# A change to a kernel

A Trainium2 kernel in raw Bass. Each change is traced through the code before it is run; then its result is given, and at the end why.

## The inputs

From the reference program:

~~~python
D_MODEL = 1024
BATCH = 1
SEQ = 256
DEPTH = 2
D_MIX = D_MODEL
GROUP_W = D_MIX // 4
ROPE_THETA = 500000.0
NORM_EPS = 1e-6
Q_BLOCK = 128
NEG = -1e30
FORCE = 1e4
F32 = jnp.float32
MLA_HEADS = 4
MLA_NOPE = 64
MLA_ROPE = 32
MLA_V = GROUP_W // MLA_HEADS
MLA_Q_RANK = 192
MLA_KV_RANK = 128
NSA_HEADS = 4
NSA_HD = GROUP_W // NSA_HEADS
NSA_ROT = NSA_HD // 4
CMP_STRIDE = 16
CMP_LEN = 2 * CMP_STRIDE
SEL_LEN = 64
SEL_TOPN = 16
WINDOW = 512
LRU_W = GROUP_W
LRU_BLOCKS = 4
LRU_BW = LRU_W // LRU_BLOCKS
LRU_C = 8.0
CONV_W = 4
SSD_HEADS = 4
SSD_HD = GROUP_W // SSD_HEADS
SSD_GROUPS = 2
SSD_STATE = 128
SSD_CHUNK = 128
SSD_DI = SSD_HEADS * SSD_HD
SSD_XBC = SSD_DI + 2 * SSD_GROUPS * SSD_STATE
MLA_COLS = MLA_Q_RANK + MLA_KV_RANK + MLA_ROPE
NSA_COLS = NSA_HEADS * NSA_HD + 6 * NSA_HD + 3 * NSA_HEADS
LRU_COLS = 2 * LRU_W
SSD_COLS = SSD_DI + SSD_XBC + SSD_HEADS
IN_COLS = MLA_COLS + NSA_COLS + LRU_COLS + SSD_COLS
D_FF = 3584
N_EXPERTS = 8
TOP_K = 2
~~~

The reference program's inputs, by name, type and shape:

~~~text
x: float32 [1, 256, 1024]
positions: int32 [256]
norm_mix: float32 [2, 1024]
w_in: float32 [2, 1024, 2544]
mla_q_norm: float32 [2, 192]
mla_w_uq: float32 [2, 192, 384]
mla_kv_norm: float32 [2, 128]
mla_w_ukv: float32 [2, 128, 512]
nsa_cmp_pe: float32 [2, 2, 32, 64]
nsa_w_cmp: float32 [2, 2, 2048, 64]
lru_conv_w: float32 [2, 4, 256]
lru_conv_b: float32 [2, 256]
lru_w_gate: float32 [2, 2, 4, 64, 64]
lru_b_gate: float32 [2, 2, 256]
lru_lambda: float32 [2, 256]
ssd_conv_w: float32 [2, 4, 768]
ssd_conv_b: float32 [2, 768]
ssd_dt_bias: float32 [2, 4]
ssd_a_log: float32 [2, 4]
ssd_d: float32 [2, 4]
group_norm: float32 [2, 4, 256]
w_out: float32 [2, 1024, 1024]
norm_ffn: float32 [2, 1024]
ffn_w_gate: float32 [1, 1024, 3584]
ffn_w_up: float32 [1, 1024, 3584]
ffn_w_down: float32 [1, 3584, 1024]
moe_router: float32 [1, 1024, 8]
moe_w_gate: float32 [1, 8, 1024, 3584]
moe_w_up: float32 [1, 8, 1024, 3584]
moe_w_down: float32 [1, 8, 3584, 1024]
norm_final: float32 [1024]
~~~

## The kernel

This version passes the check below. Parts that the changes do not touch are left out, as marked.

~~~python
from contextlib import ExitStack
import numpy as np
import concourse.bass as bass
from concourse import mybir
F32 = mybir.dt.float32
F32R = mybir.dt.float32r
I32 = mybir.dt.int32
U32 = mybir.dt.uint32
ALU = mybir.AluOpType
ACT = mybir.ActivationFunctionType
AX = mybir.AxisListType
P = 128
# ... lines 13 to 15 left out
MLA_H, NOPE, ROPE, QR, KVR = 4, 64, 32, 192, 128
QK = NOPE + ROPE
HD, NROT, NH = 64, 16, 4
CSTRIDE, CLEN = 16, 32
SSD_H, SSD_G = 4, 2
GW = 256
RING = 7
SLOT = 2048
FC = 512
SPLIT = 3
RW = 64
W_OUT_ORDER = (0, 3, 2, 1)
def trunk(nc, x, positions, norm_mix, w_in, mla_q_norm, mla_w_uq, mla_kv_norm, mla_w_ukv, nsa_cmp_pe,
# ... lines 29 to 32 left out
    S = x.shape[1]
    L = norm_mix.shape[0]
    TB = S // P
# ... lines 36 to 39 left out
    NE = moe_w_gate.shape[1]
    NC = S // CSTRIDE - 1
    O_NSA = QR + KVR + ROPE
# ... lines 43 to 51 left out
    UT = O_LRU + SSD_H
# ... lines 53 to 59 left out
    with ctx:
        def sb(name, shape, dt=F32):
            return ctx.enter_context(nc.sbuf_tensor(name, shape, dt))
        def sem(name):
            return ctx.enter_context(nc.semaphore(name))
        ring = sb("ring", [P, RING, SLOT])
        ident = sb("ident", [P, P])
# ... lines 67 to 83 left out
        ssd_par = sb("ssd_par", [P, L, 3, SSD_H])
        neg_a = sb("neg_a", [P, L, SSD_H])
# ... lines 86 to 108 left out
        def take(*shape):
            n = int(np.prod(shape))
            at = used[0]
            used[0] += n
            assert used[0] <= WORK, used
            v = work[:, at:at + n]
            if len(shape) > 1:
                names = " ".join("abcd"[:len(shape)])
                v = v.rearrange(f"p ({names}) -> p {names}", **dict(zip("bcd", shape[1:])))
            return v
# ... lines 119 to 145 left out
        utok = take(TB, UT)
        assert used[0] <= split_at
        def at(start, *shape):
            used[0] = start
            return take(*shape)
        mix_bufs = []
        for l in range(L):
            i0 = (BASE_MIX[l] + 7) % SPLIT
            b1, b2 = (split_at + SLOT * i for i in (i0, SPLIT + i0))
            b3, b4, b5, b6 = (split_at + SLOT * (SPLIT * j + (i0 + i) % SPLIT) for j in range(2) for i in (1, 2))
            mix_bufs.append((
# ... lines 157 to 163 stand in the diff
        junk = take(2, 256)
        vtok_at = used[0]
        cqn = take(TB, QR)
        ckvn = take(TB, KVR)
        vtok = at(vtok_at, TB, MLA_H, HD + 1)
        used[0] = vtok_at + TB * (QR + KVR)
        rt = take(4, TB * 4 * 16)
        gates = take(TB, 3 * NH)
        dts = take(6, TB, SSD_H)
        ot = take(GW)
        assert used[0] <= in_scratch
        used[0] = in_scratch
        prob = take(2, 4, S)
        probT = take(2, 8 * P)
        def prob_of(n):
            br, tb = AJ[n]
            if br == "cmp":
                return prob[:, n % 2, 0, 0:P].rearrange("p (h k) -> p h k", h=4)[:, :, 0:NC]
            return prob[:, n % 2, :, 0:(tb + 1) * P]
        assert used[0] <= dense_end
        used[0] = dense_end
        zs = take(TB, GW)
# ... lines 186 to 226 left out
        sel = take(TB, NE)
# ... lines 228 to 243 left out
        banks = [ctx.enter_context(nc.psum_tensor(f"bank{i}", [P, 512], F32)) for i in range(8)]
# ... lines 245 to 250 left out
        for_dve, dve_took = sem("for_dve"), sem("dve_took")
        for_act, act_took = sem("for_act"), sem("act_took")
        lam_args, lam_logs, half_b_ready = sem("lam_args"), sem("lam_logs"), sem("half_b_ready")
        rope_args, trig_ready = sem("rope_args"), sem("trig_ready")
        ms_ready, rstd_ready = sem("ms_ready"), sem("rstd_ready")
        hn_ready, proj_done = sem("hn_ready"), sem("proj_done")
        yT_hi_ready, yT_lo_ready = sem("yT_hi_ready"), sem("yT_lo_ready")
# ... lines 258 to 263 stand in the diff
        ym_ready = sem("ym_ready")
        o_ready, yn_ready, yT_ready = sem("o_ready"), sem("yn_ready"), sem("yT_ready")
        lru_conv, ssd_conv = sem("lru_conv"), sem("ssd_conv")
        lru_vec, lru_act, ssd_vec, ssd_act = sem("lru_vec"), sem("lru_act"), sem("ssd_vec"), sem("ssd_act")
        hi_ready, lo_ready, units_used = sem("hi_ready"), sem("lo_ready"), sem("units_used")
        hT_hi_ready, ident_ready = sem("hT_hi_ready"), sem("ident_ready")
# ... lines 270 to 306 left out
        AJ = [(br, tb) for br in ("mla", "sel", "win", "cmp") for tb in range(TB)]
        KV0 = O_NSA + NH * HD
# ... lines 309 to 314 left out
        AT = {key: 2 * i for i, key in enumerate(FFN_ORDER)}
# ... lines 316 to 327 left out
        mark = {}
        block = ctx.enter_context(nc.Block())
        @block.tensor
        def _(pe):
            gave = [0, 0]
            def bank(who):
                k = gave[who]
                gave[who] += 1
                if k >= 4:
                    pe.wait_ge((dve_took, act_took)[who], k - 3)
                elif who == 1 and k == 3:
                    pe.wait_ge(par_taken, 1)
                return banks[4 * who + k % 4]
            given = [0, 0]
            def give(mm, who):
                given[who] += 1
                s = (for_dve, for_act)[who]
                filled_by[who].append((s, given[who]))
                mm.then_inc(s, 1)
# ... lines 347 to 391 left out
            def ffn(n, base, x_hi, x_lo, u0, s0, more=None, first=False):
                def project(bank0, c, h, at):
                    if first and bank0 == 0 and c == 0:
                        pe.wait_ge(x0_lo, h + 1)
                    for low in (False, True):
                        w = parts_of(u0, base, at, low).rearrange("p (k n) -> p k n", k=4)
                        for i in range(n):
                            for k in range(4):
                                t = slice(i * P, (i + 1) * P)
                                if n == TB and bank0 == 0 and c == 0 and i == 0 and k % 2 == 0 and not low:
                                    pe.wait_ge(dve_took, mark["raw", 1] + 2 * h + k // 2 + 1)
# ... lines 403 to 458 left out
            for l in range(L):
# ... lines 460 to 462 left out
                (qtok, kcat, xb, xbc, qT, kT, nqT, kswT, kcT, ckv, nacs, cvals, cin, xtok, xdt, dec1, kvT2,
                 dec0) = mix_bufs[l]
                def by_token(p, n, first):
                    b = [bank(1), bank(1)]
                    for h in range(2):
                        for low in (False, True):
                            w = parts_of(p, p, h, low).rearrange("p (k n) -> p k n", k=4)
                            for tb in range(TB):
                                t = slice(tb * P, (tb + 1) * P)
                                for k in range(4):
                                    if first and tb == 0 and k % 2 == 0 and not low:
                                        pe.wait_ge(dve_took, mark["raw", 2 * l] + 2 * h + k // 2 + 1)
                                    mm = products3(b[tb][:, 0:n], hT_hi[:, 4 * h + k, t], hT_lo[:, 4 * h + k, t],
                                                   w[:, k, 0:n], h == 0 and k == 0, h == 1 and k == 3, low)
                                if h == 1 and low and tb == 0:
                                    give(mm, 1)
                        mm.then_inc(units_used, 1)
                    filled_by[1].append((units_used, p + 2))
                def by_channel(p, who, z=False, between=None):
                    b = [bank(who) for _ in range(4)]
                    for h in range(2):
                        if h == 1 and between is not None:
                            between()
                        for low in (False, True):
                            w = parts_of(p, p, h, low).rearrange("p (k n) -> p k n", k=4)
                            for i in range(4):
                                for k in range(4):
                                    start, stop = h == 0 and k == 0, h == 1 and k == 3
                                    if z and i >= 2:
                                        t = slice((i - 2) * P, (i - 1) * P)
# ... lines 493 to 500 left out
                                if h == 1 and low and i < 3:
                                    give(mm, who)
                        mm.then_inc(units_used, 1)
                    filled_by[who].append((units_used, p + 2))
                def turn_latents():
                    pe.wait_ge(cn_ready, l + 1)
                    b = bank(0)
                    for i in range(2):
                        for tb in range(TB):
                            mm = pe.transpose(b[0:96, (2 * i + tb) * P:(2 * i + tb + 1) * P],
                                              cqn[:, tb, i * 96:(i + 1) * 96], ident[:, :])
                    give(mm, 0)
                    b = bank(0)
                    for tb in range(TB):
                        mm = pe.transpose(b[:, tb * P:(tb + 1) * P], ckvn[:, tb, :], ident[:, :])
                    give(mm, 0)
                    mark["latT", l] = gave[0]
                def up_project():
                    pe.wait_ge(dve_took, mark["latT", l])
                    pe.wait_ge(mixw_in, 96 * (l + 1))
                    for tb in range(TB):
                        b = bank(1)
# ... lines 523 to 525 left out
                        give(mm, 1)
                        b = bank(1)
                        give(pe.matmul(b[:, :], ckvT[:, tb * P:(tb + 1) * P], w_ukv[:, :], start=True, stop=True), 1)
                    mark["qkv", l] = gave[1]
                by_token(p, UA, True)
                by_token(p + 2, UB + SSD_H, False)
                mark["u", l] = gave[1]
                pe.wait_ge(rdiag_ready, l + 1)
                b = bank(1)
                for tb in range(TB):
                    mm = pe.matmul(b[:, tb * P:(tb + 1) * P], ones[:, :], rdiag[:, tb, :], start=True, stop=True)
                give(mm, 1)
                mark["rrow", l] = gave[1]
                by_channel(p + 4, 0)
                by_channel(p + 6, 1, between=turn_latents)
                mark["D", l] = gave[1]
# ... lines 542 to 555 stand in the diff
                        v = utok[:, tb, KV0 + c * HD:KV0 + (c + 1) * HD]
                        t = slice(c * S + tb * P, c * S + (tb + 1) * P)
                        pe.transpose(b[0:HD, t], v, ident[:, :])
                        mm = pe.matmul(b[HD:P, t], v, ident[:, :], start=True, stop=True)
                give(mm, 1)
                b = bank(1)
                for i in range(2):
                    for tb in range(TB):
                        mm = pe.transpose(b[0:HD, i * S + tb * P:i * S + (tb + 1) * P],
                                          utok[:, tb, KV0 + (2 + 2 * i) * HD:KV0 + (3 + 2 * i) * HD], ident[:, :])
                give(mm, 1)
                mark["nsa", l] = gave[1]
                pe.wait_ge(qk_roped, l + 1)
                for src in (qtok, kcat):
                    for hp in range(2):
                        b = bank(1)
                        for i in range(2):
                            for tb in range(TB):
                                mm = pe.transpose(b[0:QK, (2 * i + tb) * P:(2 * i + tb + 1) * P],
                                                  src[:, tb, 2 * hp + i, :], ident[:, :])
                        give(mm, 1)
                pe.wait_ge(act_took, gave[1])
                def keep_busy(b, times):
                    for _ in range(times):
                        pe.matmul(b[:, 0:2 * P], ident[:, :], cbias[:, :], start=True, stop=True)
                def scores(n):
                    br, tb = AJ[n]
                    t0, t1 = tb * P, (tb + 1) * P
# ... lines 584 to 589 stand in the diff
                        if n == 7:
# ... lines 591 to 600 stand in the diff
                def turn_probs(n):
                    br, tb = AJ[n]
                    pe.wait_ge(exp_ready, 8 * l + n + 1)
                    nb = 1 if br == "cmp" else tb + 1
                    if br == "cmp":
                        pe.wait_ge(masked, 2 * l + tb + 1)
                    for g in range(nb):
                        b = bank(1)
                        if br == "cmp":
                            give(pe.transpose(b[:, 0:P], prob[:, n % 2, 0, 0:P], ident[:, :]), 1)
                            continue
                        for i in range(4):
                            h, kb = divmod(4 * g + i, nb)
                            mm = pe.transpose(b[:, i * P:(i + 1) * P],
                                              prob[:, n % 2, h, kb * P:(kb + 1) * P], ident[:, :])
                        give(mm, 1)
                    mark["probT", l, n] = gave[1]
                def products(n):
                    br, tb = AJ[n]
                    if br == "cmp":
                        pe.wait_ge(dve_took, mark["cmp", l])
                    if n == 0:
                        b_cmp = bank(0)
                        pe.wait_ge(sum_cols, 3 * l + 1)
                    if br in ("sel", "win"):
                        pe.wait_ge(sum_cols, 3 * l + 3)
                    b = bank(0)
                    if n == 0:
                        compress(b_cmp)
                    if n == 6:
                        keep_busy(b, 3)
                    pe.wait_ge(act_took, mark["probT", l, n])
                    nb = tb + 1
                    if br == "cmp":
                        mm = pe.matmul(b[:, 0:GW], probT[:, n % 2, 0:P], cvals.rearrange("p h d -> p (h d)"),
                                       start=True, stop=True)
                        nb = 0
                    for h in range(4):
                        for kb in range(nb):
                            i = h * nb + kb
                            v = {"mla": vtok[:, kb, h, :],
                                 "sel": utok[:, kb, KV0 + 3 * HD:KV0 + 4 * HD + 1],
                                 "win": utok[:, kb, KV0 + 5 * HD:KV0 + 6 * HD + 1]}[br]
                            mm = pe.matmul(b[:, h * (HD + 1):(h + 1) * (HD + 1)], probT[:, n % 2, i * P:(i + 1) * P], v,
                                           start=(kb == 0), stop=(kb == nb - 1))
                    give(mm, 0)
                    mark["pv", l, n] = gave[0]
                def compress(b):
                    pe.wait_ge(cin_ready, l + 1)
                    for c in range(2):
                        for j in range(CLEN // 2):
                            mm = pe.matmul(b[0:NC, c * HD:(c + 1) * HD], cin[:, j, c, :], w_cmp[:, j, c * HD:(c + 1) * HD],
                                           start=(j == 0), stop=(j == CLEN // 2 - 1))
                    give(mm, 0)
                    mark["ckv", l] = given[0]
                def turn_keys():
                    pe.wait_ge(dve_took, mark["ckv", l])
                    b = bank(0)
                    pe.transpose(b[0:HD, 0:NC], ckv[0:NC, 0:HD], ident[0:NC, 0:NC])
                    pe.wait_ge(spread_ready, 1)
                    give(pe.matmul(b[:, HD:2 * HD], spread[0:NC, :, :].rearrange("p h k -> p (h k)"),
                                   ckv[0:NC, HD:2 * HD], start=True, stop=True), 0)
                    mark["cmp", l] = gave[0]
                def lru_gates():
                    pe.wait_ge(lru_conv, l + 1)
                    pe.wait_ge(misc_in, 16 * N_MISC)
                    for g in range(2):
                        b = bank(1)
                        for i in range(2):
                            mm = pe.matmul(b[:, i * S:(i + 1) * S], lru_w[:, l, g, i, :], xb[:, i, :], start=True,
                                           stop=True)
                        give(mm, 1)
                    mark["lgate", l] = gave[1]
                def ssd_sums():
                    b = bank(0)
                    pe.wait_ge(ssd_act, 3 * l + 2)
                    for tb in range(TB):
                        for i in range(2):
                            mm = pe.transpose(b[:, tb * GW + i * P:tb * GW + (i + 1) * P],
                                              xbc[:, i, tb * P:(tb + 1) * P], ident[:, :])
                    give(mm, 0)
# ... lines 682 to 705 left out
                def ssd_products():
                    pe.wait_ge(dve_took, mark["cb", l])
# ... lines 708 to 735 left out
                def project_output(i):
                    if i == 0:
                        pe.wait_ge(act_took, gave[1])
# ... lines 739 to 782 left out
                pe.wait_ge(act_took, gave[1])
                if l > 0:
                    pe.wait_ge(dve_took, gave[0])
# ... lines 786 to 897 left out
        def _(sp):
# ... lines 899 to 976 left out
            for half in range(2):
                cols = slice(half * 512, (half + 1) * 512)
# ... lines 979 to 982 left out
        def _(pool):
# ... lines 984 to 998 left out
            link(pool.memset(ident[:, :], 0.0))
            pool.affine_select(out=ident[:, :], in_=ident[:, :], compare_op=ALU.not_equal, fill=1.0, base=0,
# ... lines 1001 to 1021 left out
            for tb in range(TB):
                for m, fill in ((cmask, 0.0), (cmbias, NEG)):
                    link(pool.affine_select(out=m[:, tb, :], in_=m[:, tb, :], compare_op=ALU.is_ge, fill=fill,
                                            base=tb * P - (CLEN - 1), pattern=[[-CSTRIDE, NC]],
# ... lines 1026 to 1030 left out
            def roots(n, i=0, last=True):
                c0 = 4 * sets[0] + i
                sets[0] += last
                sets[1] += n
                pool.wait_ge(ms_ready, sets[1])
                link(pool.tensor_scalar(stat[:, c0:c0 + n], stat[:, c0:c0 + n], EPS, None, ALU.add))
# ... lines 1037 to 1042 stand in the diff
                    for i, src in enumerate((ssd_dt_bias, ssd_a_log, ssd_d)):
                        pool.dma_start(ssd_par[:, :, i, :], src[:, :].partition_broadcast(P)).then_inc(misc_in, 16)
                    pool.wait_ge(lru_w_zero, 1)
                    for odd in range(2):
                        o = odd * 64
                        pool.dma_start(lru_w[o:o + 64, :, :, :, o:o + 64].rearrange("i l g k j -> i (l g k) j"),
# ... lines 1049 to 1054 left out
                        .then_inc(late_in, 16)
                    pool.dma_start(gfin[:, :], norm_final[:].partition_broadcast(P)).then_inc(late_in, 16)
                roots(4)
                pool.wait_ge(*filled_by[0][mark["latT", l] - 1])
                pool.memset(vtok[:, :, :, HD:HD + 1], 1.0).then_inc(sum_cols, 1)
                pool.wait_ge(gate_th, l + 1)
# ... lines 1061 to 1066 stand in the diff
                if l == 0:
                    pool.wait_ge(*filled_by[0][mark["cmp", 0] - 1])
                    mixer_weights(1)
                roots(1, 0, False)
                roots(1, 1)
            for tb in range(TB):
# ... lines 1073 to 1099 left out
        def _(act):
# ... lines 1101 to 1106 left out
            def filled():
                b = banks[4 + took[0] % 4]
                act.wait_ge(*filled_by[1][took[0]])
                took[0] += 1
                return b
# ... lines 1112 to 1122 left out
            def split(p, dmas=1, n=512):
# ... lines 1124 to 1128 left out
                act.activation(dst[:, :, 0:n], slot_k(p)[:, :, 0:n], ACT.Copy).then_inc(hi_ready, 1)
            def split_turned(norm, groups=range(4)):
                l, which = divmod(norm, 2)
                c0 = PR["ffn" if which else "mix"]
                for g in groups:
                    n = mark["raw", norm] + g
                    act.wait_ge(*filled_by[0][n])
                    for k in range(2):
                        hi = act.activation(hT_hi[:, 2 * g + k, :], banks[n % 4][:, k * S:(k + 1) * S], ACT.Copy,
                                            scale=par[:, l, c0 + 2 * g + k:c0 + 2 * g + k + 1])
                    hi.then_inc(hT_hi_ready, 1)
            def ffn(n, base, u0, s0, fill0, filled0, ahead, more=None):
                landed = [0] * RING
                def split(at):
# ... lines 1143 to 1148 left out
                    act.activation(w_hi[:, (base + at) % SPLIT, :], ring[:, i, :], ACT.Copy).then_inc(hi_ready, 1)
                def turned(c):
                    for i in range(n):
                        v = (c * n + i) % 2
                        act.wait_ge(hidT_done, s0 + (c * n + i + 1))
                        act.activation(hidT_hi[:, v, :], banks[2 + v][:, :], ACT.Copy).then_inc(hidT_hi_ready, 1)
# ... lines 1155 to 1179 left out
            for l in range(L):
                p = BASE_MIX[l]
                (qtok, kcat, xb, xbc, qT, kT, nqT, kswT, kcT, ckv, nacs, cvals, cin, xtok, xdt, dec1, kvT2,
                 dec0) = mix_bufs[l]
                if l == 0:
                    act.wait_ge(dve_took, 1)
# ... lines 1186 to 1198 left out
                split(p + 2, 2, UB + SSD_H)
# ... lines 1200 to 1207 left out
                for unit, n in ((0, UA), (1, UB + SSD_H)):
                    split(p + 3 + 2 * unit, 1 if unit else 2, 512 if unit else UB + SSD_H)
                    split(p + 4 + 2 * unit)
                    for tb in range(TB):
                        b = filled()
                        act.activation(utok[:, tb, unit * UA:unit * UA + n], b[:, 0:n], ACT.Copy,
                                       scale=rstd[:, 20 * l + tb:20 * l + tb + 1])\
                            .then_inc(act_took, 1)
                b = filled()
                act.activation(rrow[:, :], b[:, 0:S], ACT.Copy).then_inc(act_took, 1)
                act.wait_ge(act_took, took[0])
                for tb in range(TB):
                    mean_square(5 * l + 1, tb, utok[:, tb, 0:QR], QR, junk[:, 0, 0:QR])
                    mean_square(5 * l + 1, 2 + tb, utok[:, tb, QR:QR + KVR], KVR, junk[:, 1, 0:KVR])
                act.activation(gates[:, :, :], utok[:, :, O_LRU - 3 * NH:O_LRU], ACT.Tanh, scale=0.5)\
# ... lines 1223 to 1232 left out
                for i in range(4):
                    b = filled()
                    act.activation(xraw[:, i, 3:3 + S], b[:, 0:S], ACT.Copy).then_inc(act_took, 1)
                for tb in range(TB):
                    b = filled()
                    act.activation(qtok[:, tb, :, :], b[:, 0:MLA_H * QK].rearrange("p (h d) -> p h d", h=MLA_H),
                                   ACT.Copy).then_inc(act_took, 1)
# ... lines 1240 to 1249 stand in the diff
                b = filled()
                act.activation(kswT[0:HD, :, :], b[0:HD, :].rearrange("p (c t) -> p c t", c=2), ACT.Copy)\
                    .then_inc(act_took, 1)
                for dst in (qT, kT):
                    for hp in range(2):
                        b = filled()
                        act.activation(dst[0:QK, 2 * hp:2 * hp + 2, :],
                                       b[0:QK, :].rearrange("p (h t) -> p h t", h=2), ACT.Copy)\
                            .then_inc(act_took, 1)
                def exps(n):
                    br, tb = AJ[n]
                    act.wait_ge(dve_took, mark["scores", l, n])
                    for h in range(4):
                        p_ = prob_of(n)[:, h, :]
                        if br == "cmp":
# ... lines 1265 to 1269 left out
                def turned_probs(n):
                    br, tb = AJ[n]
                    if n >= 2:
                        act.wait_ge(*filled_by[0][mark["pv", l, n - 2] - 1])
                    for i in range(1 if br == "cmp" else tb + 1):
                        b = filled()
                        w = P if br == "cmp" else 512
                        act.activation(probT[:, n % 2, i * 512:i * 512 + w], b[:, 0:w], ACT.Copy)\
                            .then_inc(act_took, 1)
                for n in range(len(AJ) + 1):
# ... lines 1280 to 1283 left out
                    if n < len(AJ):
# ... lines 1285 to 1287 left out
                    if n == 0:
                        if l == 0:
                            act.wait_ge(half_b_ready, 1)
                        for g in range(2):
                            b = filled()
# ... lines 1293 to 1295 left out
                            e.then_inc(act_took, 1)
# ... lines 1297 to 1303 left out
                    if n == 2:
                        act.wait_ge(ssd_conv, l + 1)
                        act.activation(xbc[:, :, :], xbc[:, :, :], ACT.Silu)
                        act.activation(zs[:, :, :], zs[:, :, :], ACT.Silu).then_inc(ssd_act, 1)
                    if n == 4:
                        act.wait_ge(dve_took, mark["pv", l, 1])
                        for tb in range(TB):
                            mean_square(5 * l + 2, tb, oa[:, tb, :], GW, junk[:, 0, :])
                        act.wait_ge(dve_took, mark["dec", l])
                        act.activation(dec0[:, :, :], dec0[:, :, :], ACT.Exp)
                        act.activation(dec1[:, :, :], dec1[:, :, :], ACT.Exp).then_inc(ssd_act, 1)
                    if n == 6:
                        act.wait_ge(rstd_ready, 8 * l + 4)
                        for tb in range(TB):
                            r0 = 4 * (5 * l + 2) + tb
                            e = act.activation(yn[:, 0, tb, :], oa[:, tb, :], ACT.Copy, scale=rstd[:, r0:r0 + 1])
# ... lines 1320 to 1323 left out
                    if n == 7:
                        act.wait_ge(dve_took, mark["yT", l, 0])
                        act.activation(yT_hi[:, 0:2, :], yT[:, 0:2, :], ACT.Copy).then_inc(yT_hi_ready, 1)
                    if n == 8:
                        act.wait_ge(dve_took, mark["yT", l, 2])
                        act.activation(yT_hi[:, 2:4, :], yT[:, 2:4, :], ACT.Copy).then_inc(yT_hi_ready, 1)
# ... lines 1330 to 1332 left out
                        act.wait_ge(dve_took, mark["lsq", l])
# ... lines 1334 to 1338 left out
                act.activation(yT_hi[:, 4:6, :], yT[:, 4:6, :], ACT.Copy).then_inc(yT_hi_ready, 1)
                split(p + 12)
                split(p + 13)
                act.wait_ge(dve_took, mark["yT", l, 1])
                act.activation(yT_hi[:, 6:8, :], yT[:, 6:8, :], ACT.Copy).then_inc(yT_hi_ready, 1)
# ... lines 1344 to 1379 left out
            def split_tokens(jobs_before, u_read=None):
# ... lines 1381 to 1383 left out
                act.activation(xT_hi[:, :, :], xg[:, :, :], ACT.Copy).then_inc(xT_hi_ready, 1)
            for h in range(2):
                act.wait_ge(xg0_took, h + 1)
                act.activation(xT_hi[:, 4 * h:4 * h + 4, :], xg[:, 4 * h:4 * h + 4, :], ACT.Copy).then_inc(x0_hi, 1)
            act.wait_ge(x0_hi, 2)
            act.activation(flag2[:, :], ones[:, 0:1], ACT.Copy).then_inc(xT_hi_ready, 1)
# ... lines 1390 to 1422 left out
        def _(dve):
# ... lines 1424 to 1443 left out
            def filled():
                b = banks[took[0] % 4]
                dve.wait_ge(*filled_by[0][took[0]])
                took[0] += 1
                return b
            def take_bank(ins):
                ins.then_inc(dve_took, 1)
                dve.wait_ge(dve_took, took[0])
            def empty_bank(ins):
                ins.then_inc(dve_took, 1)
# ... lines 1454 to 1488 left out
            def split_turned(norm, groups=range(4)):
                l, which = divmod(norm, 2)
                c0 = PR["ffn" if which else "mix"]
# ... lines 1492 to 1574 left out
            for l in range(L):
# ... lines 1576 to 1629 left out
                dve.wait_ge(act_took, mark["u", l])
# ... lines 1631 to 1638 left out
                for tb in range(TB):
                    dve.tensor_scalar(cqn[:, tb, :], utok[:, tb, 0:QR], rstd[:, r0 + tb:r0 + tb + 1], None, ALU.mult)
                    ins = dve.tensor_scalar(ckvn[:, tb, :], utok[:, tb, QR:QR + KVR],
# ... lines 1642 to 1644 left out
                dve.wait_ge(act_took, mark["rrow", l])
                for i in range(4):
                    b = filled()
                    empty_bank(dve.tensor_tensor(lraw[:, i, 3:3 + S], b[:, 0:S], rrow[:, :], ALU.mult))
                cosn, sinn = trig[:, 1, :, 0:16:2], trig[:, 0, :, 0:16:2]
                def rope_nsa(c0, n, step):
                    v = utok[:, :, c0:c0 + n * step].rearrange("p t (h d) -> p t h d", h=n)
# ... lines 1652 to 1654 left out
                step(rope_nsa(O_NSA, NH, HD))
                b = filled()
# ... lines 1657 to 1659 left out
                b = filled()
# ... lines 1661 to 1664 left out
                v = utok[:, :, QR + KVR:QR + KVR + ROPE]
# ... lines 1666 to 1681 left out
                dve.wait_ge(act_took, mark["D", l])
                dve.wait_ge(dve_took, took[0])
                tell(conv(xb, lraw, "lcw", "lcb", 2, 0, 2), "lru_conv", lru_conv)
                link(dve.tensor_tensor(xraw[:, 0:4, 3:3 + S], xraw[:, 0:4, 3:3 + S],
                                       rrow.unsqueeze(1).broadcast_to([P, 4, S]), ALU.mult))
                step(conv(xbc, xraw, "scw", "scb", 6, 0, 3))
                dve.wait_ge(act_took, mark["qkv", l])
                sh = [P, TB, MLA_H, ROPE // 2]
                v = qtok[:, :, :, NOPE:QK]
                step(rope((v[:, :, :, 0:16], v[:, :, :, 16:32]), trig[:, 1, :, :].unsqueeze(2).broadcast_to(sh),
                          trig[:, 0, :, :].unsqueeze(2).broadcast_to(sh), sh))
                kpe = utok[:, :, QR + KVR:QR + KVR + ROPE].unsqueeze(2).broadcast_to([P, TB, MLA_H, ROPE])
                tell(dve.tensor_copy(kcat[:, :, :, NOPE:QK], kpe), "qk_roped", qk_roped)
                for i in range(2):
                    b = filled()
                    empty_bank(dve.tensor_tensor(xraw[:, 4 + i, 3:3 + S], b[:, 0:S], rrow[:, :], ALU.mult))
                for tb in range(TB):
                    b = filled()
                    empty_bank(dve.tensor_scalar(zs[:, tb, :], b[:, 0:GW], rstd[:, 20 * l + tb:20 * l + tb + 1], None,
                                                 ALU.mult))
                step(conv(xbc, xraw, "scw", "scb", 6, 3, 4))
                dve.wait_ge(act_took, mark["nsa", l])
                for half in range(2):
                    r = slice(half * HD, (half + 1) * HD)
                    at = half * (CLEN // 2)
                    src = kvT2[r, :, at:at + 16 * NC].rearrange("p c (n j) -> p j c n", j=16)
                    pos = pe_t[r, l, :, :].rearrange("p c j -> p j c").unsqueeze(3)\
                        .broadcast_to([HD, CLEN // 2, 2, NC])
                    ins = dve.tensor_tensor(cin[r, :, :, :], src, pos, ALU.add)
                tell(ins, "cin", cin_ready)
                dve.wait_ge(gate_th, l + 1)
                step(dve.tensor_scalar(gates[:, :, :], gates[:, :, :], 0.5, 0.5, ALU.mult, ALU.add))
                def score_rows(n):
                    br, tb = AJ[n]
                    nk = NC if br == "cmp" else (tb + 1) * P
                    if n >= 2:
                        dve.wait_ge(act_took, mark["probT", l, n - 2])
                    per = 4 if br == "cmp" else 512 // nk
                    scale = float(QK if br == "mla" else HD) ** -0.5
                    m = cmbias[:, tb, :] if br == "cmp" else cbias[:, P - tb * P:2 * P]
                    for g in range(4 // per):
                        b = filled()
                        for i in range(per):
                            h = g * per + i
                            ins = dve.tensor_tensor_reduce(prob_of(n)[:, h, :], b[:, i * nk:(i + 1) * nk], m,
                                                           -scale, -NEG, ALU.add, ALU.min, rmin[:, n, h:h + 1])
                        empty_bank(ins)
                def mask_cmp(n):
                    tb = AJ[n][1]
                    dve.wait_ge(exp_ready, 8 * l + n + 1)
                    tell(dve.tensor_tensor(prob_of(n), prob_of(n),
                                           cmask[:, tb:tb + 1, :].broadcast_to([P, 4, NC]), ALU.mult),
                         "masked", masked)
                weighed = {}
                def weights_of(n, sums):
                    br, tb = AJ[n]
                    weighed[n] = step(dve.reciprocal(coef[:, n, :], sums))
                    if br != "mla":
                        i = ("cmp", "sel", "win").index(br)
                        after(weighed[n])
                        weighed[n] = step(dve.tensor_tensor(coef[:, n, :], coef[:, n, :],
                                                            gates[:, tb, i:i + 3 * NH - 2:3], ALU.mult))
                def outputs(n):
                    br, tb = AJ[n]
                    b = filled()
                    w = HD if br == "cmp" else HD + 1
                    heads = b[:, 0:4 * w].rearrange("p (h d) -> p h d", h=4)
                    if br != "cmp":
                        weights_of(n, heads[:, :, HD])
                    after(weighed[n])
                    c = coef[:, n, :].unsqueeze(2).broadcast_to([P, 4, HD])
                    dst = {"mla": oa[:, tb, :], "sel": ob[:, tb, :]}.get(br, ot[:, :])
                    out_ins = dve.tensor_tensor(dst.rearrange("p (h d) -> p h d", h=4),
                                                heads[:, :, 0:HD], c, ALU.mult)
                    if br in ("win", "cmp"):
# ... lines 1757 to 1759 left out
                    if br in ("win", "cmp"):
                        ins = dve.tensor_tensor(ob[:, tb, :], ob[:, tb, :], ot[:, :], ALU.add)
                        if n == len(AJ) - 1:
# ... lines 1763 to 1765 left out
                def turned_output(grp):
                    b = filled()
# ... lines 1768 to 1778 left out
                for n in range(len(AJ) + 2):
                    if n >= 2 and AJ[n - 2][0] == "cmp":
                        dve.wait_ge(exp_ready, 8 * l + n - 1)
                        weights_of(n - 2, rsum[:, n - 2, :])
                    if n < len(AJ):
                        score_rows(n)
                    if n == 4:
                        b = filled()
                        empty_bank(dve.tensor_copy(xtok[:, :, :], b[:, :].rearrange("p (t c) -> p t c", t=TB)))
                        b = filled()
                        take_bank(dve.tensor_scalar(nacs[:, :, :], b[:, 0:TB * SSD_H].rearrange("p (t h) -> p t h", t=TB),
                                                    -1.0, None, ALU.mult))
                        for hp in range(2):
                            b = filled()
                            for i in range(2):
                                h = 2 * hp + i
                                dve.scalar_tensor_tensor(out=dec0[:, h, :], in0=b[:, i * S:(i + 1) * S],
                                                         scalar=nacs[:, 0, h:h + 1], in1=dbound[:, :],
                                                         op0=ALU.add, op1=ALU.min)
                                ins = dve.scalar_tensor_tensor(out=dec1[:, h, :], in0=b[:, i * S + P:(i + 1) * S],
                                                               scalar=nacs[:, 1, h:h + 1], in1=dbound[:, 0:P],
                                                               op0=ALU.add, op1=ALU.min)
                            empty_bank(ins)
                        for tb in range(TB):
                            step(dve.tensor_tensor(xdt[:, tb, :].rearrange("p (h d) -> p h d", h=SSD_H),
                                                   xtok[:, tb, :].rearrange("p (h d) -> p h d", h=SSD_H),
                                                   dts[:, 4, tb, :].unsqueeze(2).broadcast_to([P, SSD_H, HD]), ALU.mult))
                    if n == 2:
                        b = filled()
# ... lines 1808 to 1826 left out
                    if n == 1:
                        dve.wait_ge(act_took, mark["lgate", l])
# ... lines 1829 to 1854 left out
                    if n == 6:
# ... lines 1856 to 1874 left out
                        dve.wait_ge(dve_took, took[0])
# ... lines 1876 to 1952 left out
            c0 = 4 * (5 * (L - 1) + 4)
# ... lines 1954 to 1966 left out
            signal(dve.tensor_tensor(sel[:, :, :], hot[:, 0, :, :], hot[:, 1, :, :], ALU.add), "sel", sel_ready)
# ... lines 1968 to 2155 left out
~~~

## The check

Each version is built for the chip and then run in the instruction-level simulator with its race detector on. The run must end, and the outputs must be finite and agree with the reference within bounds. A version can fail by a data race, a semaphore race, a deadlock, NaN or inf, wrong values, a read of memory that it has not written, or a refusal by the build. The simulator fills memory that was never written with NaN and refuses most reads of bytes that still belong to an earlier tile.

## Change 1, to the kernel above

~~~diff
--- before.py
+++ after.py
@@ -157,7 +157,7 @@
                 at(b1, TB, MLA_H, QK), take(TB, MLA_H, QK),
                 at(b2, 2, S), take(6, S),
                 at(b3, MLA_H, S), take(MLA_H, S),
-                at(b4, NH, S), take(2, S), take(NC), take(2 * HD), take(TB, SSD_H), take(4, HD),
+                at(b4, NH // 2, S), take(2, S), take(NC), take(2 * HD), take(TB, SSD_H), take(4, HD),
                 at(b5, CLEN // 2, 2, NC), take(TB, GW), take(TB, GW), take(SSD_H, P), at(used[0] - SSD_H * P, 2, S),
                 at(b6, SSD_H, S)))
         used[0] = split_end
@@ -258,6 +258,7 @@
         spread_ready = sem("spread_ready")
         sum_cols = sem("sum_cols")
         half_made, last_sums = sem("half_made"), sem("last_sums")
+        keys_in = sem("keys_in")
         cn_ready = sem("cn_ready")
         qk_roped, nsa_roped, cin_ready, gate_th = sem("qk_roped"), sem("nsa_roped"), sem("cin_ready"), sem("gate_th")
         exp_ready, masked = sem("exp_ready"), sem("masked")
@@ -542,14 +543,13 @@
                 by_channel(p + 8, 0, z=True, between=up_project)
                 p += 10
                 pe.wait_ge(nsa_roped, l + 1)
+                b = bank(1)
                 for hp in range(2):
-                    b = bank(1)
-                    for i in range(2):
-                        c0 = O_NSA + (2 * hp + i) * HD
-                        for tb in range(TB):
-                            mm = pe.transpose(b[0:HD, (2 * i + tb) * P:(2 * i + tb + 1) * P],
-                                              utok[:, tb, c0:c0 + HD], ident[:, :])
-                    give(mm, 1)
+                    c0 = O_NSA + 2 * hp * HD
+                    for tb in range(TB):
+                        mm = pe.transpose(b[:, (2 * hp + tb) * P:(2 * hp + tb + 1) * P],
+                                          utok[:, tb, c0:c0 + 2 * HD], ident[:, :])
+                give(mm, 1)
                 b = bank(1)
                 for c in range(2):
                     for tb in range(TB):
@@ -584,6 +584,9 @@
                     nk = NC if br == "cmp" else t1
                     if br == "cmp":
                         pe.wait_ge(dve_took, mark["cmp", l])
+                        pe.wait_ge(keys_in, 32 * (l + 1))
+                    elif br == "sel":
+                        pe.wait_ge(keys_in, 32 * l + 16)
                     per = 4 if br == "cmp" else 512 // nk
                     for g in range(4 // per):
                         b = bank(0)
@@ -591,10 +594,10 @@
                             keep_busy(b, 2)
                         for i in range(per):
                             h = g * per + i
-                            q, k = {"mla": (qT[0:QK, h, t0:t1], kT[0:QK, h, 0:nk]),
-                                    "cmp": (nqT[0:HD, h, t0:t1], kcT[0:HD, :]),
-                                    "sel": (nqT[0:HD, h, t0:t1], kswT[0:HD, 0, 0:nk]),
-                                    "win": (nqT[0:HD, h, t0:t1], kswT[0:HD, 1, 0:nk])}[br]
+                            r = slice(h % 2 * HD, (h % 2 + 1) * HD)
+                            nq = nqT[r, h // 2, t0:t1]
+                            q, k = {"mla": (qT[0:QK, h, t0:t1], kT[0:QK, h, 0:nk]), "cmp": (nq, kcT[r, :]),
+                                    "sel": (nq, kswT[r, 0, 0:nk]), "win": (nq, kswT[r, 1, 0:nk])}[br]
                             mm = pe.matmul(b[:, i * nk:(i + 1) * nk], q, k, start=True, stop=True)
                         give(mm, 0)
                     mark["scores", l, n] = gave[0]
@@ -1037,6 +1040,8 @@
                 pool.tensor_tensor(rstd[:, c0:c0 + n], stat[:, c0:c0 + n], minus_half[:, 0:n], ALU.pow)\
                     .then_inc(rstd_ready, 1)
             for l in range(L):
+                (qtok, kcat, xb, xbc, qT, kT, nqT, kswT, kcT, ckv, nacs, cvals, cin, xtok, xdt, dec1, kvT2,
+                 dec0) = mix_bufs[l]
                 roots(1, 0, False)
                 roots(1, 1)
                 if l == 0:
@@ -1061,6 +1066,10 @@
                 pool.memset(utok[:, :, KV0 + 6 * HD:KV0 + 6 * HD + 1], 1.0).then_inc(sum_cols, 1)
                 pool.wait_ge(*filled_by[1][mark["nsa", l] - 1])
                 pool.memset(utok[:, :, KV0 + 4 * HD:KV0 + 4 * HD + 1], 1.0).then_inc(sum_cols, 1)
+                pool.wait_ge(act_took, mark["nsa", l])
+                pool.dma_start(kswT[HD:P, :, :], kswT[0:HD, :, :]).then_inc(keys_in, 16)
+                pool.wait_ge(dve_took, mark["cmp", l])
+                pool.dma_start(kcT[HD:P, :], kcT[0:HD, :]).then_inc(keys_in, 16)
                 roots(2, 0, False)
                 roots(2, 2)
                 roots(2)
@@ -1240,10 +1249,9 @@
                     v = filled()[:, :].rearrange("p (h d) -> p h d", h=MLA_H)
                     act.activation(kcat[:, tb, :, 0:NOPE], v[:, :, 0:NOPE], ACT.Copy)
                     act.activation(vtok[:, tb, :, 0:HD], v[:, :, NOPE:], ACT.Copy).then_inc(act_took, 1)
-                for hp in range(2):
-                    b = filled()
-                    act.activation(nqT[0:HD, 2 * hp:2 * hp + 2, :],
-                                   b[0:HD, :].rearrange("p (h t) -> p h t", h=2), ACT.Copy).then_inc(act_took, 1)
+                b = filled()
+                act.activation(nqT[:, :, :], b[:, :].rearrange("p (h t) -> p h t", h=2), ACT.Copy)\
+                    .then_inc(act_took, 1)
                 b = filled()
                 act.activation(kvT2[:, :, :], b[:, :].rearrange("p (c t) -> p c t", c=2), ACT.Copy)\
                     .then_inc(act_took, 1)
~~~

### Trace

1. The hunks, in order.
- Line 157: `nqT` shrinks from `NH, S` to `NH // 2, S`; the takes after it move down 512 elements.
- Line 258: new semaphore `keys_in`.
- Line 542: the query transposes use one `bank(1)` with 128 output partitions and one `give`, formerly two banks.
- Line 584: PE waits on `keys_in` for "cmp" and "sel".
- Line 591: odd heads read `nqT`, `kcT`, `kswT` on partitions 64..127.
- Line 1037: Pool unpacks `mix_bufs[l]`.
- Line 1061: Pool gains two waits and two SBUF-to-SBUF DMAs on `keys_in`.
- Line 1240: ACT drains one bank into `nqT`.

2. Space and layout. With S = 256 the `b4` group becomes 512 + 512 + 15 + 128 + 8 + 256 elements, smaller than before and inside the same slot. No new overlap arises. `kswT` starts 512 elements into the slot, right after `nqT`.

3. Transposes. Input `utok[:, tb, c0:c0 + 2 * HD]` is 128 by 128, fp32. Output column blocks `2 * hp + tb` are 0, 1, 2, 3, filling 512 columns. Partitions 0..63 hold head 2hp, 64..127 head 2hp+1. ACT's `"p (h t) -> p h t", h=2` gives `nqT[:, hp, tb*128...]`. PE reads `nqT[r, h // 2, t0:t1]`: h = 0 rows 0..63 hp 0; h = 1 rows 64..127 hp 0; h = 3 rows 64..127 hp 1. The indices agree.

4. Bank counts. PE drops one `bank(1)` and one `give` per layer; ACT drops one `filled()` and one `act_took` increment. The marks come from `gave[1]` and shift together. `pe.wait_ge(act_took, gave[1])` before the scores still covers the `nqT` copy. Balanced.

5. `keys_in` values. AJ with TB = 2: mla 0, 1; sel 2, 3; win 4, 5; cmp 6, 7. Layer 0: sel waits 16, cmp waits 32. Layer 1: 48 and 64. Can the `kcT` DMA's increments fill the count of 16? It is issued after `pool.wait_ge(dve_took, mark["cmp", l])`. The bank for that mark comes from `turn_keys`, whose call site is left out. If it precedes `scores(2)`, both DMAs can be in flight on one semaphore while PE waits for 16: Pool does not wait for the first DMA to complete before it issues the second. The Trainium skill, "DMA: Bandwidth & Descriptors", warns that a later DMA's early engine completions can fill such a count. `compress` runs in `products(0)` and DVE takes a bank at `if n == 2:` after `score_rows(2)`, which needs `scores(2)`, which needs `keys_in` >= 16. If that take is the `cmp` bank, the second DMA follows the first wait. The body at lines 1808 to 1826 is left out, so this stays a possibility, not a finding.

6. Deadlock through Pool? Pool now blocks on `dve_took` at `mark["cmp", l]` before `roots(2, 0, False)`, `roots(2, 2)`, `roots(2)`. Per layer `rstd_ready` counts: two roots at the top (2), `roots(4)` (3), then these three (4, 5, 6), then two (7, 8). ACT waits `rstd_ready, 8 * l + 4` at n == 6, and the `mean_square` feeding that root is at n == 4. PE needs `sum_cols, 3 * l + 3` for sel products; those memsets precede the new waits. The cmp bank is produced ahead of anything needing root 4. No cycle appears in the printed lines.

7. Who writes the upper halves? `kswT[HD:P]` and `kcT[HD:P]` are written only by the new DMAs. Source `kswT[0:HD]` is written by ACT's copy that brings `act_took` to `mark["nsa", l]`, and Pool waits for it. Source `kcT[0:HD]` is written by DVE in left-out lines; PE's own `pe.wait_ge(dve_took, mark["cmp", l])` guards the same bytes, and Pool uses that wait. "win" has no wait of its own, but PE passed the sel wait at n = 2 earlier in its stream. Earlier users of those slot bytes (`w_hi` splits) are ordered ahead of ACT's writes into the lower partitions, and the DMA follows those writes. Dtypes match, no cast.

8. Operand legality. For odd h, `q` and `k` both start at partition 64 with K = 64, and the output starts at partition 0. That is a row tile at position 64, an allowed start. Even heads use the row tile at 0.

9. Neighbours on PE inside `scores`. The output is `b[:, i * nk:(i + 1) * nk]` with one `b` per `g`.
- n = 2 (sel, tb 0): nk = 128, per = 4, one bank. Four matmuls h = 0..3 write columns 0..127, 128..255, 256..383, 384..511 of that bank, on all 128 partitions, with row tiles 0, 64, 0, 64.
- n = 3: nk = 256, per = 2; each bank gets h even then h odd, tiles 0 and 64.
- n = 6, 7 (cmp): nk = 15, per = 4, the same alternation.
Between consecutive matmuls of the `for i in range(per)` loop there is no wait and no increment; only `give(mm, 0)` follows the last. Before the change every matmul in a bank used the tile at partition 0.

10. Are these writes ordered? The Trainium skill, "TensorE: Matmul & The Clock Gate", states that matmuls start and end in program order, but that those on distinct row groups run concurrently, starting a few nanoseconds apart. The Trainium skill, "PSUM — Partial Sum Buffer", states that different row tiles may not access one bank at the same time, that software must synchronise them, and that two such writes into one bank and quadrant raise the collision error at four or more fp32 columns. Here h = 0 and h = 1 write the same bank on all four quadrants, 128 columns each. Disjoint columns do not help. This is a PSUM bank conflict, first at layer 0, n = 2, on every schedule.

11. Remaining places. The mla branch keeps its operands and one tile position. `start=True` on each matmul clears only written-bits, and nothing accumulates, so values would be right apart from the collision. Layer 1's DMAs target its own `mix_bufs[1]` slot and follow PE's wait for 32 in layer 0.

12. Weighing. The row-tile conflict of steps 9 and 10 follows from printed lines and is certain at `scores(2)` of layer 0. The shared-semaphore question of step 5 sits at the wait just before those matmuls, but depends on left-out lines and likely closes. The conflict ranks first; the version is expected to fail with a PSUM bank conflict between unsynchronised matmuls, reported as a data race.

Verdict before the run: it fails with a data race (chance of passing: 22 in 100).

### Result

The version failed with a data race.

~~~text
PsumBankConflict: PSUM bank conflict (core 0): PE WRITE(bank2) and the earlier PE WRITE(bank2) both use PSUM bank 2, partitions 0-31, and nothing orders them: the earlier instruction is PE instruction #470 and engine PE is only synchronized with PE instructions through #457. PSUM collision: two Tensor Engine matmuls from different row tiles (stationary operands at SBUF partitions 0 and 64, tiling mode 64x128) write the same PSUM bank quadrant (partitions 0-127 and 0-127) without ordering. The PE array runs different row tiles of one tiling mode concurrently; on trn2 this is NRT error 1004 (PSUM_COLLISION) at 4 or more fp32 columns per matmul and silently wrong sums at 1-2 columns.
Prior Instruction I-605 :  PE Matmult wait:S[dve_took]>=15 out=[dt.float32@bank2_set:[[512, 128], [1, 128]]] in=[dt.float32@work_set+5152:[[24832, 64], [1, 128]], dt.float32@work_set+4640:[[24832, 64], [1, 128]]] start_tensor_calc=True stop_tensor_calc=True tile_size=(64, 128) tile_position=(0, 0) 
Current Instruction I-606 :  PE Matmult out=[dt.float32@bank2_set+128:[[512, 128], [1, 128]]] in=[dt.float32@work_set+1594400:[[24832, 64], [1, 128]], dt.float32@work_set+1593888:[[24832, 64], [1, 128]]] start_tensor_calc=True stop_tensor_calc=True tile_size=(64, 128) tile_position=(64, 0) 
~~~

## Trying a fix

Steps 9 and 10 found this fault. PE #470, I-606, is head 1 at `tile_position=(64, 0)`; I-605 is head 0 at `(0, 0)`, in the same bank2. A repair must order the row tiles within every sel, win and cmp bank; a completion wait between parities does so with bank counts unchanged.

~~~diff
--- before.py
+++ after.py
@@ -260,4 +260,5 @@
         half_made, last_sums = sem("half_made"), sem("last_sums")
         keys_in = sem("keys_in")
+        even_rows = sem("even_rows")
         cn_ready = sem("cn_ready")
         qk_roped, nsa_roped, cin_ready, gate_th = sem("qk_roped"), sem("nsa_roped"), sem("cin_ready"), sem("gate_th")
@@ -341,4 +342,5 @@
                 return banks[4 * who + k % 4]
             given = [0, 0]
+            evens = [0]
             def give(mm, who):
                 given[who] += 1
@@ -593,6 +595,10 @@
                         if n == 7:
                             keep_busy(b, 2)
-                        for i in range(per):
+                        for i in sorted(range(per), key=lambda i: i % 2):
                             h = g * per + i
+                            if br != "mla" and i == 1:
+                                evens[0] += 1
+                                mm.then_inc(even_rows, 1)
+                                pe.wait_ge(even_rows, evens[0])
                             r = slice(h % 2 * HD, (h % 2 + 1) * HD)
                             nq = nqT[r, h // 2, t0:t1]
~~~

Each bank now receives its even heads, then PE waits for the last of them, then the odd heads; `give` stays on the last odd matmul. Columns still follow `i`, so DVE reads the same layout. The new count rises by one per bank and only PE uses it, so no deadlock follows. What remains is step 5's `keys_in` question: `score_rows(2)` precedes `outputs(0)`, and `b_cmp` is claimed just before that output's bank, so it likely closes. Left-out lines remain a risk. Chance of passing: 84 in 100.

The patched version passed the check.

The run confirms that a completion wait between even and odd heads closes the conflict; the patched version was not run on a chip. The first try's "PE #470, I-606" is false: "the earlier instruction is PE instruction #470" means I-605, head 0. The patch cures the fault and gives up the overlap of the two row tiles inside a bank. A bank per parity, in `scores` and `score_rows`, should also remove the fault and keep that overlap, so the try's "must order" was too strict. The forecast's `keys_in` order guessed at left-out lines.

## Why change 1 failed

The rule comes from the message and the PSUM page cited in step 10: different row tiles may not write one bank and quadrant at the same time, even in disjoint columns. In the original `scores` loop every `q` and `k` started at partition 0, so the heads of one bank shared a row tile start and queue order was enough. By that page a chip is harmed: error 1004 at four or more fp32 columns, here 128.

The trace in hindsight. The deciding steps were 9 and 10, and they hold. Step 5's doubt about two DMAs sharing `keys_in` rested on left-out lines and the unprinted call site of `turn_keys`. Increments of the second DMA are safe for the wait for 16 if that DMA is ordered after the wait. The patched version keeps those waits and DMAs, and its run reported no semaphore race. Step 6 leaned on unprinted placement of the cmp bank; no deadlock came in the passing run. Step 7's writer of `kcT[0:HD]` was also unprinted.

To carry over. When a change moves matmul operands to a different start partition, list the row tile of every matmul that writes each PSUM bank, and check that no two row tiles of one tiling mode write the same bank and quadrant without a completion wait or an explicit drain between them; disjoint columns do not protect.
